# A change to a kernel

A Trainium2 kernel in raw Bass. Each change is traced through the code before it is run; then its result is given, and at the end why.

## The inputs

From the reference program:

~~~python
D_MODEL = 2048
BATCH = 1
SEQ = 256
DEPTH = 1
CHUNK = 64
Q_BLOCK = 128
ROPE_THETA = 10000.0
EPS = 1e-6
MIX_WIDTH = D_MODEL
HEAD_DIM = 128
A_WIDTH = MIX_WIDTH // 2
B_WIDTH = MIX_WIDTH - A_WIDTH
A_HEADS = A_WIDTH // HEAD_DIM
B_HEADS = B_WIDTH // HEAD_DIM
IDX_HEADS = 16
IDX_DIM = 64
TOPK_MAX = 256
SPLITS = (A_WIDTH, A_WIDTH, A_WIDTH, A_WIDTH, IDX_HEADS * IDX_DIM, IDX_DIM, IDX_HEADS,
          B_WIDTH, B_WIDTH, B_WIDTH, B_WIDTH)
N_IN = sum(SPLITS)
DEPTH_2 = 2
N_A = DEPTH_2 // 2
N_B = DEPTH_2 - N_A
POOL_WINDOWS = (2, 4, 8, 16)
N_POOL_GROUPS = len(POOL_WINDOWS)
POOL_GROUP = D_MODEL // N_POOL_GROUPS
N_DIFF_HEADS = D_MODEL // 256
DIFF_HEAD_DIM = D_MODEL // N_DIFF_HEADS // 2
V_HEAD_DIM = 2 * DIFF_HEAD_DIM
ROT_DIM = DIFF_HEAD_DIM // 4
ROPE_THETA_2 = 500000.0
D_FF = -(-8 * D_MODEL // (3 * 256)) * 256
_drawn_inputs = setup_inputs
def setup_inputs(seed=0):
    out = dict(first_inputs(seed))
    for name, value in second_inputs(seed + 1).items():
        if name != "x":
            out[name + "_2"] = value
    return out
def setup_inputs(seed=0):
    import zlib
    import numpy as np
    out = dict(_drawn_inputs(seed))
    spreads = {}
    factors = {'norm_g': 6.629,
     'q_norm_g': 8.0,
     'k_norm_g': 8.0,
     'idx_k_norm_g': 8.0,
     'hgrn_lb_logits': 8.0,
     'hgrn_norm_g': 27.035,
     'lambda_k1_2': 200.0,
     'lambda_k2_2': 200.0,
     'norm_mix_pre_2': 8.0,
     'norm_mix_post_2': 8.0,
     'norm_ffn_pre_2': 6.196,
     'norm_ffn_post_2': 8.0,
     'pool_scale_2': 6.328,
     'kv_norm_2': 8.0,
     'subln_gain_2': 38.973,
     'lambda_q1_2': 8.0}
    for name, (base, spread) in spreads.items():
        noise = np.random.default_rng([zlib.crc32(name.encode()), seed]).standard_normal(out[name].shape)
        drawn = base * np.exp(spread * noise) if base else spread * noise
        out[name] = jnp.asarray(drawn.astype(out[name].dtype))
    for name, factor in factors.items():
        out[name] = (out[name] * factor).astype(out[name].dtype)
    return out
~~~

## The kernel

This version passes the check below. Parts that the changes do not touch are left out, as marked.

~~~python
import numpy as np
import concourse.bass as bass
from concourse import mybir
F32 = mybir.dt.float32
F32R = mybir.dt.float32r
I32 = mybir.dt.int32
ALU = mybir.AluOpType
ACT = mybir.ActivationFunctionType
AX = mybir.AxisListType
P = 128
D = 2048
KT = D // P
T = 256
TT = T // P
HALF = 512
GW = 2 * HALF
SEG = 1024
IDX_D, IDX_H = 64, 16
SMALL = IDX_D + IDX_H
HEADS, HD = 8, 128
# ... lines 21 to 34 left out
RING = 5
HI_SLOTS = 4
SLAB = 2048
# ... lines 38 to 64 left out
class Stage:
    def __init__(self, name, groups, slabs, kt, halves, width, tiles, src, lhs, cols=SLAB, gain=None, k0=0):
        self.name, self.groups, self.slabs, self.kt = name, groups, slabs, kt
        self.halves, self.width, self.tiles = halves, width, tiles
        self.src = src
# ... lines 70 to 73 left out
    def bank(self, t, n):
        return TT * t + n
    def k(self, s, kk):
        return self.k0 + s * self.kt + kk
def build(nc, t_in, out):
    KB = 1024
    base = 8448
    def at(name, shape, kb, dtype=F32):
        return nc.alloc_sbuf_tensor_at(name, shape, dtype, offset=base + int(kb * KB))
    sem = nc.alloc_semaphore
# ... lines 84 to 96 left out
    proj = at("proj", [P, 9, TT, SEG], G0)
    I_Q, A_Q, A_K, A_V, A_G, R_F, R_Q, R_I, R_G = 0, 1, 2, 3, 4, 5, 6, 0, 8
    def slot(i):
        return G0 + 8 * i
    xn0 = at("xn0", [P, TT, D], slot(5))
# ... lines 102 to 110 stand in the diff
    gate_raw = [at(f"gate_raw{i}", [P, SLAB], kb) for i, kb in enumerate((G0 + 79, X1, X0, slot(8), slot(6)))]
    qiT = at("qiT", [P, IDX_H // 2, T], X0)
    relu = at("relu", [P, 2, 2, T], X1)
    sq_out = at("sq_out", [P, SEG], X1 + 4)
    turn_c = at("turn_c", [P, 2, TT, HD], slot(7) + 4)
    turn_s = at("turn_s", [P, 2, TT, HD], slot(7) + 6)
# ... lines 117 to 167 left out
    gcols = at("gcols", [P, 8, KT], S0 + 0.5)
# ... lines 169 to 177 left out
    ones = at("ones", [P, P], S0 + 6.5)
    rows2 = at("rows2", [2 * KT, P], S0 + 7)
    rstd, c_col, lb_col = stats[:, 12:14], at("c_col", [P, KT], S0 + 6.3125), at("lb_col", [P, 2 * HEADS], S0 + 6.375)
    gs, sh = at("gs", [P, KT], S0 + 6.4375), at("sh", [P, KT], S0 + 7.5)
# ... lines 182 to 188 left out
    N_MIX, N_POOL, N_FFN0, N_KV, N_Q, N_FFN1, B_SHIFT, B_SCALE = range(8)
    acc = nc.alloc_psum_tensor("acc", [P, 4, HALF], F32)
    wk = nc.alloc_psum_tensor("wk", [P, 4, HALF], F32)
    def wide(w, cols0, s0=0):
        def src(g, s, part):
# ... lines 194 to 198 left out
    ada_w, w_in = t_in["ada_w"][0], t_in["w_in"][0]
    R0 = 5 * SEG + SMALL
    FIRST = [4 * SEG, 0, SEG, 2 * SEG, 3 * SEG, R0 + SEG]
    FIRST_SEGS = (I_Q, A_Q, A_K, A_V, A_G, R_F)
# ... lines 203 to 221 left out
    S = Stage
    st_q1 = S("quarter1", 3, 2, 2, 2, HALF, 2, wide(w_in, FIRST), h)
    st_q2 = S("quarter2", 3, 2, 2, 2, HALF, 2, wide(w_in, FIRST, 2), h, k0=KT // 4)
    st_first = S("first", 3, 4, 2, 2, HALF, 2, wide(w_in, FIRST[3:]), h)
    st_second = S("second", 6, 4, 2, 2, HALF, 2, wide(w_in, FIRST, 4), h, k0=KT // 2)
# ... lines 227 to 236 left out
    slabs = [(st, g, s) for st in (st_q1, st_q2, st_first) for g in range(st.groups) for s in range(st.slabs)]
    slabs += [(st_second, 0, s) for s in range(4)] + [(st_small, 0, s) for s in range(2)]
    slabs += [(st_second, g, s) for g in range(1, 6) for s in range(4)]
    for st in (st_rest, st_out, st_pool, st_gu[0], st_down[0], st_k, st_q, st_v, st_o, st_gu[1], st_down[1]):
        slabs += [(st, g, s) for g in range(st.groups) for s in range(st.slabs)]
# ... lines 242 to 249 stand in the diff
    GATE_IN = (2, 1, 3, 1, 2, 3, 2, 3, 0, 4, 0, 4, 0, 3, 3, 0)
# ... lines 251 to 260 stand in the diff
        return m
    def gain_k(m, kk):
        st, g, s = slabs[m]
        return 4 * (2 * g + s) + kk if st is st_pool else 2 * s + kk
    def ada_slot(a):
        if a < 4:
            return raw[:, 1 + a]
        if a < N_QUARTER:
            return early_raw[a - 4]
        if a in (11, 12):
            return early_raw[a - 9]
        return ada_raw[ada_ring(a)] if a < N_MOD else gate_raw[GATE_IN[a - N_MOD]]
    def ada_wait(eng, a):
        if a < 4:
            eng.wait_ge(raw_landed[1 + a], 32)
        elif a < N_QUARTER:
            eng.wait_ge(early_landed[a - 4], 32)
        elif a in (11, 12):
            eng.wait_ge(early_landed[a - 9], 64)
        elif a < 11:
            eng.wait_ge(quarter_landed[a - 8], 32)
        elif a < N_MOD:
            eng.wait_ge(ada_landed[ada_ring(a)], 32 * (1 + (a - 13) // 3))
        else:
# ... lines 285 to 291 stand in the diff
        if s == 0 or st is st_pool:
            for t in range(st.tiles):
                for n in ([s] if st is st_pool else range(st.halves)):
                    b = st.bank(t, n)
                    use[st.name, g, b] = used[b]
                    used[b] += 1
                    ends = (t == 1) if st is st_pool else (t == st.tiles - 1 and n == st.halves - 1)
# ... lines 299 to 301 left out
    raw_landed = [sem(f"raw_landed{r}") for r in range(RING)]
    early_landed = [sem(f"early_landed{i}") for i in range(4)]
# ... lines 304 to 307 left out
    ada_added, ada_turned, mod_ready = sem("ada_added"), sem("ada_turned"), sem("mod_ready")
    hi_made = sem("hi_made")
    slab_split = sem("slab_split")
# ... lines 311 to 316 stand in the diff
    gate_b_in, pool_in, post0_in, diff_in, post1_in = (
        sem(n) for n in ("gate_b_in", "pool_in", "post0_in", "diff_in", "post1_in"))
    vec_step, pool_step = sem("vec_step"), sem("pool_step")
    i_turned, small_turned, ik_squares, ik_turned = (
        sem(n) for n in ("i_turned", "small_turned", "ik_squares", "ik_turned"))
    head_squares, head_turned, heads_scaled, k_scaled, small_out = (
        sem(n) for n in ("head_squares", "head_turned", "heads_scaled", "k_scaled", "small_out"))
# ... lines 324 to 328 left out
    x_half, x_back = sem("x_half"), sem("x_back")
    m_rstd_ready = sem("m_rstd_ready")
    x_piece = sem("x_piece")
    bands_ready, pool_rstd = sem("bands_ready"), sem("pool_rstd")
    rstd_ready = sem("rstd_ready")
    xn_parked = sem("xn_parked")
    turned, h_hi_made, h_ready = sem("turned"), sem("h_hi_made"), sem("h_ready")
    g_turned, g_hi_made, g_ready = sem("g_turned"), sem("g_hi_made"), sem("g_ready")
    m_squares = sem("m_squares")
    stored = sem("stored")
    lb_ready, lb_exp, lb_out, ag_silu = sem("lb_ready"), sem("lb_exp"), sem("lb_out"), sem("ag_silu")
# ... lines 340 to 344 left out
        sem(n) for n in ("r_turned", "r_act", "r_forget", "r_keep", "r_log"))
# ... lines 346 to 379 left out
    K_FILLS, Q_FILLS, SCORES, TURNS, NORMS = 10, 1, 3, 5, 13
    D_VALUES_AT = {11: (0, 1), 12: (2,), 13: (3,)}
    def fills_at(stage, n):
        first = (K_FILLS, Q_FILLS)[stage]
# ... lines 384 to 396 left out
    def free_at(st, g, t, n):
        b = st.bank(t, n)
        return acc_free[b], use[st.name, g, b] + 1
    def bank_wait(eng, st, g, t, n):
        b = st.bank(t, n)
        if (st.name, g, b) in done_no:
            eng.wait_ge(acc_done[b], done_no[st.name, g, b])
        elif st is st_pool:
# ... lines 405 to 419 stand in the diff
    def _(sp):
        def const(name, dst):
            a, w = CONSTS[name]
            sp.dma_start(dst, t_in["consts"][:, a:a + w]).then_inc(consts_in, 16)
        const("ident", ident[:])
        sp.dma_start(rows2[0:KT, :], t_in["c"][0].rearrange("(k p) -> k p", p=P)).then_inc(rows_in, 16)
        sp.dma_start(rows2[KT:2 * KT, :], t_in["hgrn_lb_logits"].rearrange("a (k p) -> (a k) p", p=P)).then_inc(rows_in, 16)
        def wait_summed(a):
            if a in PE_ADA:
                sp.wait_ge(ada_taken, PE_ADA.index(a) + 1)
            else:
                sp.wait_ge(ada_added, added(a + 1))
        def ada_fetch(a, landed):
            for part in range(2):
# ... lines 434 to 457 stand in the diff
                sp.wait_ge(slab_used, m - RING + 1)
            for part in range(2):
                src, (a, b), how = st.src(g, s, part)
                if how is None:
                    dst = raw[:, r, a:b]
                elif how == "part":
                    dst = raw[:, r, :].rearrange("p (k h n) -> p k h n", k=2, h=2)[:, :, part, :]
                else:
                    dst = raw[:, r, a:b].rearrange("p (k n) -> p k n", n=how)
                sp.dma_start(dst, src).then_inc(raw_landed[r], 16)
        for t in range(TT):
            for half in range(2):
                c = slice(half * GW, (half + 1) * GW)
                sp.wait_ge((x_half, x_ready)[half], 6 + t + 1)
                sp.dma_start(out[0, t * P:(t + 1) * P, c], x[:, t, c]).then_inc(stored, 16)
        sp.wait_ge(stored, 16 * 2 * TT)
    @block.tensor
    def _(pe):
        def product(st, g, s, tokens=range(TT), between=None):
# ... lines 477 to 479 left out
            if st.lhs is gt:
                pe.wait_ge(g_ready, 2 * FG * (st is st_down[1]) + s + 1)
            w_hi, w_lo = hi[:, m % HI_SLOTS], lo[:, place(m) % RING]
            if st is st_small:
                pe.wait_ge(h_ready, k_end)
                if s == 0:
                    pe.wait_ge(acc_free[0], use[st.name, g, 0])
                o = acc[0:SMALL, 0, 0:T]
                for kk in range(st.kt):
                    k, c = st.k(s, kk), slice(kk * SMALL, (kk + 1) * SMALL)
                    pe.matmul(o, w_hi[:, c], h_hi[:, :, k, :], start=k == 0, stop=False)
                    pe.matmul(o, w_lo[:, c], h_hi[:, :, k, :], start=False, stop=False)
                    mm = pe.matmul(o, w_hi[:, c], h_lo[:, :, k, :], start=False, stop=k == KT - 1)
                mm.then_inc(slab_used, 1)
                return
            for t in tokens:
                if st.lhs is not gt:
                    pe.wait_ge(h_ready, h_needed(st, k_end, t))
# ... lines 498 to 504 stand in the diff
                    for kk in range(st.kt):
                        if between and kk == 0 and n == 1 and st is not st_pool:
                            between()
                        if between and kk == 2:
                            between()
                        if st is st_pool:
                            k, first, last, a = (2 * g + s) * 4 + kk, kk == 0, kk == 3, kk * HALF
# ... lines 512 to 522 stand in the diff
                    elif last:
                        mm.then_inc(acc_done[b], 1)
        def run(st):
            for g in range(st.groups):
                for s in range(st.slabs):
# ... lines 528 to 542 left out
        def first_products(st, turn, banks_read=None, between=None):
# ... lines 544 to 568 left out
        def skewed_end(st, g, between, ahead=2):
            last = range(st.slabs - ahead, st.slabs)
# ... lines 571 to 574 left out
        def skewed_start(st, turn, turned=2):
# ... lines 576 to 588 left out
        pe.wait_ge(consts_in, 16)
        pe.wait_ge(rows_in, 16 * 2)
        pe.transpose(acc[:, 1, 0:2 * KT], rows2[:], ident[0:2 * KT, 0:2 * KT]).then_inc(rows_turned, 1)
# ... lines 592 to 599 stand in the diff
        def turn_xn(i):
            for kk in range(2):
                for t in range(TT):
# ... lines 603 to 643 stand in the diff
        fills.append([ik2[:, t, :] for t in range(TT)])
        for seg in (A_Q, A_K):
            for hp in range(4):
                fills.append([proj[:, seg, t, hh * HD:(hh + 1) * HD] for hh in (2 * hp, 2 * hp + 1) for t in range(TT)])
# ... lines 648 to 653 left out
        def i_scores(j):
            t, pair = j // 8, j % 8
# ... lines 656 to 701 left out
        def r_fill(i):
            seg, hp = (R_F if i < 4 else R_Q), i % 4
            bank = 2 + i % 2 if i < 4 else i % 4
# ... lines 705 to 726 left out
        def r_add(chunks, quad):
            last = 2 * chunks[-1] + quad
            if last < 4:
                pe.wait_ge(r_masked, last + 1)
            else:
                pe.wait_ge(r_state, last - 3)
# ... lines 733 to 740 left out
        def r_sum(i):
# ... lines 742 to 746 left out
            for c in range(4):
                hd = 4 * quad + c
                for half in range(2):
# ... lines 750 to 753 left out
                    ins = pe.matmul(wk[half * 64:half * 64 + 64, i, c * P:(c + 1) * P], r_qs[:, hd, tok:tok + 64],
                                    r_st[n - 1][:, hd, :], start=False, stop=True, skip_group_check=True)
            ins.then_inc(r_summed, 1)
        for m in range(N_FRONT):
            if m == 5:
                product(*slabs[m], (0,))
                second_columns()
                product(*slabs[m], (1,))
# ... lines 762 to 769 stand in the diff
                    ins = pe.transpose(wk[:, 0, t * P:t * P + SMALL], kiT[0:SMALL, t * P:(t + 1) * P],
                                       ident[0:SMALL, 0:SMALL])
# ... lines 772 to 830 left out
        def gate_rows(s):
            if number["out", 0, s] != T_GATE:
                return
            pe.wait_ge(ada_added, added(N_ADA))
# ... lines 835 to 846 left out
        def pool_turn(i):
# ... lines 848 to 851 left out
            for kk in range(4):
# ... lines 853 to 855 left out
                else:
                    pe.matmul(wk[:, i % 4, c:c + P], x_block(k, 1), bands[:, q, 1, P:T], start=kk == 0, stop=False,
                              skip_group_check=True)
# ... lines 859 to 915 left out
        def d_fill(i):
# ... lines 917 to 923 left out
            for c, (hd, t) in enumerate([(hd, t) for hd in (2 * hp, 2 * hp + 1) for t in range(TT)]):
                if i < 8:
                    src = kv[:, hd // 8, t, (hd % 8) * HD:(hd % 8 + 1) * HD]
                else:
                    src = q2[:, t, hd * HD:(hd + 1) * HD]
# ... lines 929 to 996 left out
    def _(act):
        made = [0]
        def conv(m):
            st = slabs[m][0]
            r = place(m) % RING
            act.wait_ge(raw_landed[r], 32 * (m // RING + (2 if r else 1)))
# ... lines 1003 to 1016 left out
        def run(st, evac, post=None):
# ... lines 1018 to 1024 left out
        def split(j, first, last):
            for i in range(first, last):
                t, q = FILLS_OF[j][i]
                act.wait_ge(turned, 8 * j + i + 1)
                dst = ho_hi if j == 5 and q < 2 else h_hi
                act.activation(dst[:, t, 4 * q:4 * q + 4, :], wk[:, i % 4, :].rearrange("p (k c) -> p k c", k=4), ACT.Copy
                               ).then_inc(h_hi_made, 1)
        def split_first(j, st):
            split(j, 0, 4)
            conv_to(number[st.name, 0, 2])
            split(j, 4, 6)
            conv_to(number[st.name, 0, 3])
# ... lines 1037 to 1043 stand in the diff
                src = xnT[:, :, k, :]
                act.activation(h_raw[:, k % 4].rearrange("p (t c) -> p t c", t=TT), src, ACT.Identity,
                               bias=sh[:, k:k + 1], scale=gs[:, k:k + 1])
                act.activation(h_hi[:, :, k, :], src, ACT.Identity,
                               bias=sh[:, k:k + 1], scale=gs[:, k:k + 1]).then_inc(h_hi_made, 1)
# ... lines 1049 to 1061 left out
        act.activation(c_col[:], c_col[:], ACT.Silu).then_inc(c_silu, 1)
# ... lines 1063 to 1067 left out
        for t in range(TT):
            act.activation(xn0[:, t], x[:, t], ACT.Copy, scale=rstd[:, t:t + 1]).then_inc(xn_ready, 1)
        def park(i):
            act.wait_ge(turned, i + 1)
            act.activation(xnT[:, :, 2 * i:2 * i + 2, :], wk[:, i % 4, :].rearrange("p (k t c) -> p t k c", k=2, t=TT), ACT.Copy
                           ).then_inc(xn_parked, 1)
# ... lines 1074 to 1082 left out
        def seg_evac(st, g, seg, func=ACT.Copy):
            for t in range(TT):
                for n in range(2):
# ... lines 1086 to 1091 stand in the diff
        turned_to = [(qiT, 2 * b2) for b2 in range(4)] + [(None, 0)] + [(qT, 2 * hp) for hp in range(4)] + \
                    [(kT, 2 * hp) for hp in range(4)]
        def a_fill_out(i):
            act.wait_ge(a_turned, i + 1)
            d, b = turned_to[i]
            dst = kiT[:] if d is None else d[:, b:b + 2, :].rearrange("p a t -> p (a t)")
            act.activation(dst, wk[:, 2 + i % 2, 0:dst.shape[1]], ACT.Copy).then_inc(a_out_act, 1)
# ... lines 1099 to 1112 left out
        def a_pts(j):
# ... lines 1114 to 1117 left out
            if t == 0:
                src = wk[:, 2, :].rearrange("p (e k q) -> p e k q", e=2, k=2)[:, :, 0, :]
                dst = probsT[:, hp].rearrange("p (e k) q -> p e k q", e=2)[:, :, 0, :]
            else:
                src = wk[:, 2, :]
                dst = probsT[:, hp].rearrange("p c q -> p (c q)")
            act.activation(dst, src, ACT.Copy).then_inc(a_pT, 1)
        def r_fill_out(i):
            hp = i % 4
            act.wait_ge(r_turned, i + 1)
            dst = (r_k if i < 4 else r_qs)[:, 2 * hp:2 * hp + 2, :].rearrange("p a t -> p (a t)")
            act.activation(dst, wk[:, 2 + i % 2 if i < 4 else i % 4, :], ACT.Sigmoid if i < 4 else ACT.Silu).then_inc(r_act, 1)
        def head_sums(seg, t):
            first = 16 * (seg == A_K) + 8 * t
            seg_wait(act, st_second, 1 + (seg == A_K))
            if first:
                act.wait_ge(head_squares, first)
            for hd in range(HEADS):
                act.activation(sq_out[:, hd * HD:(hd + 1) * HD], proj[:, seg, t, hd * HD:(hd + 1) * HD], ACT.Square,
                               accum_out=head_sq[:, first + hd:first + hd + 1]).then_inc(head_squares, 1)
        def k_scale(t):
            act.wait_ge(heads_scaled, 1)
            for hd in range(HEADS):
                v, c = proj[:, A_K, t, hd * HD:(hd + 1) * HD], 16 + 8 * t + hd
                act.activation(v, v, ACT.Copy, scale=head_rstd[:, c:c + 1]).then_inc(k_scaled, 1)
# ... lines 1143 to 1154 stand in the diff
                    seg_evac(st, g, REST_SEGS[g], ACT.Silu if g == 2 else ACT.Copy)
            if m < N_FRONT - 1:
                conv_to(m + 3)
# ... lines 1158 to 1168 left out
            if m == T_AG:
                seg_wait(act, st_second, 4)
                act.activation(proj[:, A_G], proj[:, A_G], ACT.Silu).then_inc(ag_silu, 1)
# ... lines 1172 to 1348 left out
        def k_evac(g, st=st_k, g0=0):
            for t in range(TT):
                b = st.bank(t, 0)
                bank_wait(act, st, g, t, 0)
                act.activation(kv[:, g0 + g, t, 0:HALF], acc[:, b, :], ACT.Copy, scale=rstd[:, t:t + 1]
                               ).then_inc(acc_free[b], 1)
        run(st_k, k_evac)
        def q_evac(g):
            for t in range(TT):
                bank_wait(act, st_q, g, t, 0)
                act.activation(q2[:, t, g * GW:g * GW + HALF], acc[:, st_q.bank(t, 0), :], ACT.Copy,
                               scale=rstd[:, t:t + 1]).then_inc(acc_free[st_q.bank(t, 0)], 1)
# ... lines 1361 to 1376 left out
        def d_fills_out(stage, n):
            for i in fills_at(stage, n):
                if i % 2 == 0:
                    act.wait_ge(d_turned, i + 1)
                    hp = i % 8
                    act.activation((k2T, q2T)[stage][:, 2 * hp:2 * hp + 2, :].rearrange("p a t -> p (a t)"),
                                   wk[:, i % 4, :], ACT.Copy).then_inc(d_out_act, 1)
# ... lines 1384 to 1418 left out
    def _(vec):
        steps = [0]
        made, ada_next = [0], [0]
        def step(ins):
            steps[0] += 1
            ins.then_inc(vec_step, 1)
            vec.wait_ge(vec_step, steps[0])
        def ada(a):
# ... lines 1427 to 1435 stand in the diff
                    vec.wait_ge(ada_added, added(a) + kk)
                    ins = vec.scalar_tensor_tensor(out=dst[:], in0=src, scalar=c_col[:, k:k + 1], in1=dst[:],
                                                   op0=ALU.mult, op1=ALU.add)
                ins.then_inc(ada_added, 1)
# ... lines 1440 to 1444 left out
        def conv(m):
# ... lines 1446 to 1449 left out
            for kk in range(n):
                c, k = slice(kk * w, (kk + 1) * w), gain_k(m, kk)
                vec.wait_ge(hi_made, 2 * m + 2 * kk // n + 1)
# ... lines 1453 to 1463 left out
        def run(st, evac, post=None):
# ... lines 1465 to 1492 left out
        def split_first(j, st, between=None):
# ... lines 1494 to 1500 left out
        def split_modulated(i):
            vec.wait_ge(h_hi_made, 2 * i + 2)
# ... lines 1503 to 1519 stand in the diff
            rsqrt(rstd[:], stats[:, 0:2], D, stats[:, 4:6], stats[:, 6:8])
            vec.sem_inc(rstd_ready, 1)
        vec.wait_ge(rows_turned, 1)
        vec.tensor_copy(c_col[:], acc[:, 1, 0:KT]).then_inc(cols_out, 1)
        step(vec.tensor_copy(lb_col[:], acc[:, 1, KT:2 * KT]))
        vec.wait_ge(c_silu, 1)
        ada_to(1)
        vec.wait_ge(rows_turned, 2)
        step(vec.tensor_copy(gcols[:].rearrange("p a k -> p (a k)"), acc[:, 0, 0:P]))
        step(vec.memset(ones[:], 1.0))
        step(vec.tensor_scalar(gcols[:, B_SCALE, :], gcols[:, B_SCALE, :], 1.0, None, ALU.add))
        ada_to(4)
        vec.wait_ge(x0_squares, TT)
# ... lines 1533 to 1544 stand in the diff
        conv_to(2)
        def tables():
            vec.wait_ge(xn_ready, TT)
# ... lines 1548 to 1567 left out
            vec.tensor_scalar(A[1], A[3], -1.0, float(np.pi / 2), ALU.mult, ALU.add).then_inc(angles_ready, 1)
# ... lines 1569 to 1575 left out
        def lower():
# ... lines 1577 to 1580 left out
            vec.tensor_scalar(omlb, lb, -1.0, 1.0, ALU.mult, ALU.add).then_inc(lb_out, 1)
# ... lines 1582 to 1587 left out
        def i_sum(j):
            t, pair = j // 8, j % 8
# ... lines 1590 to 1672 left out
        def rope_index(v, a, b, heads, t, last):
# ... lines 1674 to 1681 left out
            vec.tensor_tensor(v[:, :, 1, :], a[:, :, 1, :], b[:, :, 0, :], ALU.add).then_inc(last, 1)
# ... lines 1683 to 1694 left out
        def rope_heads(seg, t):
# ... lines 1696 to 1702 left out
            vec.tensor_tensor(v, a, b, ALU.add).then_inc(head_turned, 1)
            vec.wait_ge(head_turned, 2 * i + t + 1)
        def head_scales():
            rsqrt(head_rstd[:], head_sq[:], HD, head_t1[:], head_t2[:])
# ... lines 1707 to 1713 stand in the diff
                        o = proj[:, FIRST_SEGS[g], t, n * HALF:(n + 1) * HALF]
                        bank_wait(vec, st, g, t, n)
                        vec.tensor_tensor(o, acc[:, b, :], o, ALU.add).then_inc(acc_free[b], 1)
# ... lines 1717 to 1722 left out
            if m in T_IROPE:
# ... lines 1724 to 1726 left out
                else:
                    seg_wait(vec, st_second, 0)
# ... lines 1729 to 1740 left out
                head_scales()
            if m == T_LB:
                bounds()
# ... lines 1744 to 1752 stand in the diff
                split_modulated(i + 1)
            if m == T_IFILL:
# ... lines 1755 to 1964 left out
        def k_evac(g, st=st_k, g0=0):
# ... lines 1966 to 2021 left out
        def lam_gains():
            vec.wait_ge(diff_in, 16 * 7)
            step(vec.tensor_tensor(lam4[:, 0:2, :], lam4[:, 0:2, :], lam4[:, 2:4, :], ALU.mult))
            vec.tensor_reduce(lam_s, lam4[:, 0:2, :], AX.X, ALU.add).then_inc(lam_sums, 1)
# ... lines 2026 to 2056 left out
        for t in range(TT):
# ... lines 2058 to 2060 left out
            vec.wait_ge(acc_free[2 * t + 1], use["down1", 1, 2 * t + 1] + 1)
# ... lines 2062 to 2064 left out
    def _(pool):
        steps = [0]
        def step(ins):
            steps[0] += 1
            ins.then_inc(pool_step, 1)
            pool.wait_ge(pool_step, steps[0])
        def early_rows():
            for name, dst in (("inv_freq", inv_freq), ("chunk_causal", chunk_causal), ("chunk_start", chunk_start)):
                a, w = CONSTS[name]
                pool.dma_start(dst[:], t_in["consts"][:, a:a + w]).then_inc(phase_in, 16)
            pool.dma_start(pos_i[:], t_in["positions"].rearrange("b (t p) -> p (b t)", p=P),
                           allow_slow_non_contiguous=True).then_inc(pos_in, 16)
            for name, dst in (("q_norm_g", qn_g), ("k_norm_g", kn_g), ("idx_k_norm_g", ik_g), ("hgrn_norm_g", rn_g)):
                pool.dma_start(dst[:], t_in[name][0:1, :].to_broadcast([P, dst.shape[1]])).then_inc(bc_in, 16)
        for a in range(13, N_MOD):
            pool.wait_ge(ada_added, added(a - 4 if a < N_START else a - 2))
            for part in range(2):
                src, dst = ada_part(a, part)
                pool.dma_start(dst, src).then_inc(ada_landed[ada_ring(a)], 16)
# ... lines 2084 to 2090 stand in the diff
            pool.wait_ge(sem, value)
            for part in range(2):
                src, dst = ada_part(N_MOD + i, part)
                pool.dma_start(dst, src).then_inc(gate_landed[GATE_IN[i]], 16)
        for i, before in enumerate((N_MOD - 3, N_MOD - 2, N_MOD - 1, N_MOD + 1, N_MOD, N_MOD + 2, N_MOD + 4, N_MOD + 5)):
            gate_slab(i, ada_added, added(before + 1))
# ... lines 2097 to 2099 left out
        pool.dma_start(gate[0:1, GW:D], t_in["ada_b"][0:1, 2 * D + GW:3 * D]).then_inc(gate_b_in, 16)
# ... lines 2101 to 2114 left out
        pool.dma_start(pscale[:], t_in["pool_scale_2"][0:1, :].to_broadcast([P, D])).then_inc(pool_in, 16)
        pool.dma_start(gain_g[:], t_in["norm_mix_post_2"][0:1, :].to_broadcast([P, D])).then_inc(pool_in, 16)
# ... lines 2117 to 2123 left out
        pool.dma_start(gain_a[:], t_in["norm_ffn_post_2"][0:1, :].to_broadcast([P, D])).then_inc(post0_in, 16)
        pool.wait_ge(x_ready, 4)
        for name, dst in (("causal", causal[:]), ("rope2", rope2[:].rearrange("p t f -> p (t f)"))):
            a, w = CONSTS[name]
            pool.dma_start(dst, t_in["consts"][:, a:a + w]).then_inc(diff_in, 16)
# ... lines 2129 to 2132 left out
        for buf, rotated, st in ((kv, k2_rotated, st_k), (q2, q2_rotated, st_q)):
            for g in range(2):
                seg_wait(pool, st, g)
                for t in range(TT):
                    part = kv[:, g, t, :] if buf is kv else q2[:, t, g * GW:(g + 1) * GW]
# ... lines 2138 to 2149 left out
        pool.dma_start(gain_g[:], t_in["norm_mix_post_2"][1:2, :].to_broadcast([P, D])).then_inc(mix1_in, 16)
        pool.wait_ge(slab_used, number["gu1", FG - 1, 7] + 1)
        pool.dma_start(gain_a[:], t_in["norm_ffn_post_2"][1:2, :].to_broadcast([P, D])).then_inc(post1_in, 16)
# ... lines 2153 to 2171 left out
~~~

## The check

Each version is built for the chip and then run in the instruction-level simulator with its race detector on. The run must end, and the outputs must be finite and agree with the reference within bounds. A version can fail by a data race, a semaphore race, a deadlock, NaN or inf, wrong values, a read of memory that it has not written, or a refusal by the build. The simulator fills memory that was never written with NaN and refuses most reads of bytes that still belong to an earlier tile.

## Change 1, to the kernel above

~~~diff
--- before.py
+++ after.py
@@ -102,9 +102,7 @@
     tmp1 = at("tmp1", [P, SEG], G0 + 79)
     tmp2 = at("tmp2", [P, SEG], G0 + 83)
     gate = at("gate", [P, D], slot(7))
-    quarter_sum = at("quarter_sum", [P, 4, HALF], slot(7))
-    ada_sum = [quarter_sum[:, 0], quarter_sum[:, 1], quarter_sum[:, 2], quarter_sum[:, 3], tmp1, tmp2,
-               gate[:, 0:GW], gate[:, GW:D]]
+    ada_sum = [gate[:, 0:GW], gate[:, GW:D], tmp1, tmp2, gate[:, 0:GW], gate[:, GW:D]]
     ang = at("ang", [P, 4, TT * 96], X1)
     ada_raw = [at("ada_raw0", [P, SLAB], slot(8)), at("ada_raw1", [P, SLAB], X0), at("ada_raw2", [P, SLAB], X1)]
     early_raw = [at(f"early_raw{i}", [P, SLAB], slot(1 + i)) for i in range(4)]
@@ -242,8 +240,7 @@
     number = {(st.name, g, s): m for m, (st, g, s) in enumerate(slabs)}
     N_SLABS = len(slabs)
     N_FRONT = number["out", 0, 0]
-    ADA_COLS = (0, D, HALF, D + HALF, GW, D + GW, 2 * D, 2 * D + GW)
-    ADA_END = (4, 8, 12, 16, 24, 32, 40, 48)
+    ADA_COLS = (0, HALF, GW, D + GW, 2 * D, 2 * D + GW)
     N_ADA, N_MOD, N_QUARTER, N_START = 48, 32, 8, 16
     PE_ADA = (1, 3)
     GATE_AT = (24, 25, 26, 27, 28, 30, 32, 33, 47, 49, 52, 54, 55, 66, 68, 72)
@@ -251,10 +248,6 @@
     def ada_until(m):
         gates = sum(t <= m for t in GATE_AT)
         return N_MOD + gates if gates else (7, 8, 9, 11, 13, 14, 16)[m] if m < 7 else min(N_START + m - 7, N_MOD)
-    def ada_block(a):
-        return a // 4 if a < N_START else 4 + (a - N_START) // 8
-    def ada_rows(a):
-        return range(4 * (a % 4), 4 * (a % 4) + 4) if a < N_START else range(2 * (a % 8), 2 * (a % 8) + 2)
     def ada_ring(a):
         return (a - 8) % 3 if a < 11 else (a - 13) % 3
     def place(m):
@@ -285,7 +278,7 @@
             i = a - N_MOD
             eng.wait_ge(gate_landed[GATE_IN[i]], 32 * (GATE_IN[:i].count(GATE_IN[i]) + 1))
     def added(a):
-        return sum(len(ada_rows(i)) for i in range(a) if i not in PE_ADA)
+        return 2 * (a - sum(p < a for p in PE_ADA))
     use, done_no = {}, {}
     used, signalled = [0] * 4, [0] * 4
     for st, g, s in slabs:
@@ -311,6 +304,7 @@
     slab_used = sem("slab_used")
     acc_done = [sem(f"acc_done{b}") for b in range(4)]
     acc_free = [sem(f"acc_free{b}") for b in range(4)]
+    acc_loaded = [sem(f"acc_loaded{b}") for b in range(4)]
     consts_in, rows_in, gains_in, x_in, pos_in, bc_in, phase_in = (
         sem(n) for n in ("consts_in", "rows_in", "gains_in", "x_in", "pos_in", "bc_in", "phase_in"))
     m_gained = sem("m_gained")
@@ -405,15 +399,18 @@
             eng.wait_ge(slab_used, number[st.name, g, n] + 1)
         else:
             eng.wait_ge(slab_used, number[st.name, g, st.slabs - 1] + 1)
+    LOADED = [("quarter2", 1), ("quarter2", 2), ("second", 1), ("second", 2), ("second", 3)]
     def seg_wait(eng, st, g):
         for t in range(st.tiles):
             for n in range(st.halves):
                 eng.wait_ge(*free_at(st, g, t, n))
     def ada_part(a, part):
-        n = len(ada_rows(a)) // 2
-        k, c = ada_rows(a)[n * part], ADA_COLS[ada_block(a)]
-        src = ada_w[k * P:(k + n) * P, c:c + GW // n].rearrange("(k p) n -> p k n", p=P)
-        return src, ada_slot(a)[:, part * GW:(part + 1) * GW].rearrange("p (k n) -> p k n", k=n)
+        k, c = 2 * (a % 8) + part, ADA_COLS[a // 8]
+        dst = ada_slot(a)[:, part * GW:(part + 1) * GW]
+        if a >= N_START:
+            return ada_w[k * P:(k + 1) * P, c:c + GW], dst
+        both = ada_w[k * P:(k + 1) * P, 0:2 * D].rearrange("p (e n) -> p e n", e=2)
+        return both[:, :, c:c + HALF], dst.rearrange("p (e n) -> p e n", e=2)
     block = nc.Block()
     block.__enter__()
     @block.sync
@@ -434,24 +431,39 @@
                 src, dst = ada_part(a, part)
                 sp.dma_start(dst, src).then_inc(landed, 16)
         for a in range(4):
+            if a >= 2:
+                ada_wait(sp, a - 2)
             ada_fetch(a, raw_landed[1 + a])
         for a in range(4, N_QUARTER - 1):
+            ada_wait(sp, a - 2)
             ada_fetch(a, early_landed[a - 4])
+        ada_wait(sp, 5)
         for m in range(N_SLABS):
             st, g, s = slabs[m]
             r = place(m) % RING
             if m == 1:
+                ada_wait(sp, 6)
                 ada_fetch(N_QUARTER - 1, early_landed[3])
+                sp.wait_ge(raw_landed[0], 32)
+                sp.wait_ge(early_landed[3], 16)
             if m == 2:
+                ada_wait(sp, N_QUARTER - 1)
                 ada_fetch(8, quarter_landed[0])
+                sp.wait_ge(raw_landed[1], 64)
             if m == 3:
+                ada_wait(sp, 8)
                 for a in (9, 10):
                     sp.wait_ge(xn_ready, a - 8)
                     ada_fetch(a, quarter_landed[a - 8])
+                    sp.wait_ge(raw_landed[2], 64)
+                ada_wait(sp, 9)
             if m == 4:
+                ada_wait(sp, 10)
                 for a in (11, 12):
                     sp.wait_ge(ada_added, added(a - 4))
                     ada_fetch(a, early_landed[a - 9])
+                    sp.wait_ge(raw_landed[3], 64)
+                ada_wait(sp, 11)
             if 1 <= m < RING:
                 wait_summed(m - 1)
             elif m:
@@ -498,7 +510,9 @@
                 for n in ([s] if st is st_pool else range(st.halves)):
                     b = st.bank(t, n)
                     if m == 0:
-                        pe.wait_ge(mod_ready, (1, 2, 2, 2)[b])
+                        pe.wait_ge(mod_ready, (1, 1, 2, 2)[b])
+                    elif s == 0 and (st.name, g) in LOADED:
+                        pe.wait_ge(acc_loaded[b], LOADED.index((st.name, g)) + 1)
                     elif s == 0 or st is st_pool:
                         pe.wait_ge(acc_free[b], use[st.name, g, b])
                     o = acc[:, b, 0:st.width]
@@ -512,11 +526,13 @@
                         else:
                             k, a = st.k(s, kk), (kk * st.halves + n) * st.width
                             first, last = s == 0 and kk == 0, s == st.slabs - 1 and kk == st.kt - 1
+                            first = first and (st.name, g) not in LOADED
                         c = slice(a, a + st.width)
                         l_hi, l_lo = st.lhs(k, t)
-                        pe.matmul(o, l_hi, w_hi[:, c], start=first, stop=False)
-                        pe.matmul(o, l_hi, w_lo[:, c], start=False, stop=False)
-                        mm = pe.matmul(o, l_lo, w_hi[:, c], start=False, stop=last)
+                        loaded = (st.name, g) in LOADED
+                        pe.matmul(o, l_hi, w_hi[:, c], start=first, stop=False, skip_group_check=loaded)
+                        pe.matmul(o, l_hi, w_lo[:, c], start=False, stop=False, skip_group_check=loaded)
+                        mm = pe.matmul(o, l_lo, w_hi[:, c], start=False, stop=last, skip_group_check=loaded)
                     ends_slab = (t == st.tiles - 1) and (st is st_pool or n == st.halves - 1)
                     if ends_slab:
                         mm.then_inc(slab_used, 1)
@@ -592,8 +608,8 @@
         pe.wait_ge(gains_in, 16 * 7)
         pe.transpose(acc[:, 0, 0:P], rows[:], ident[:]).then_inc(rows_turned, 1)
         def ada_columns(block, cols):
-            pe.wait_ge(ada_added, added(ADA_END[block]))
-            for k in range(4 if block < 4 else 8):
+            pe.wait_ge(ada_added, added(8 * (block + 1)))
+            for k in range(GW // P):
                 ins = pe.matmul(cols[:, k:k + 1], ada_sum[block][:, k * P:(k + 1) * P], ones[:, 0:1],
                                 start=True, stop=True)
             ins.then_inc(ada_turned, 1)
@@ -603,41 +619,37 @@
                     b = (kk * TT + t) * P
                     ins = pe.transpose(wk[:, i % 4, b:b + P], xn0_block(2 * i + kk, t), ident[:])
             return ins
-        def ada_direct(a, f):
-            for kk, k in enumerate(ada_rows(a)):
-                b = kk * HALF + f * P
-                ins = pe.matmul(shift_col(f), ada_slot(a)[:, b:b + P], c_col[:, k:k + 1],
-                                start=a == PE_ADA[0] and f == 0 and kk == 0, stop=False, skip_group_check=True)
-            return ins
-        def shift_col(f):
-            return acc[:, 3, f:f + 1]
-        def scale_col(f):
-            return acc[:, 2 - f // 2, f % 2:f % 2 + 1]
+        def quarter_col(banks, e, f):
+            b = 2 * (f // 2) + e
+            return banks[:, b, f % 2:f % 2 + 1]
+        def quarter_columns(block, banks, start):
+            pe.wait_ge(ada_added, added(8 * (block + 1)))
+            for pair in range(2):
+                for e in range(2):
+                    for f in (2 * pair, 2 * pair + 1):
+                        ins = pe.matmul(quarter_col(banks, e, f), ada_sum[block][:, e * HALF + f * P:e * HALF + (f + 1) * P],
+                                        ones[:, 0:1], start=start, stop=True, skip_group_check=not start)
+                ins.then_inc(ada_turned, 1)
         pe.wait_ge(c_silu, 1)
+        pe.wait_ge(ada_added, added(3))
         for a in PE_ADA:
             ada_wait(pe, a)
-            for f in range(4):
-                ins = ada_direct(a, f)
+            for e in range(2):
+                for f in range(4):
+                    for part in range(2):
+                        b = part * GW + e * HALF + f * P
+                        ins = pe.matmul(quarter_col(acc, e, f), ada_slot(a)[:, b:b + P], c_col[:, 2 * a + part:2 * a + part + 1],
+                                        start=a == PE_ADA[0] and f % 2 == 0 and part == 0, stop=False, skip_group_check=True)
             ins.then_inc(ada_taken, 1)
-        pe.wait_ge(ada_added, added(4))
-        for f in range(4):
-            ins = pe.matmul(shift_col(f), ada_sum[0][:, f * P:(f + 1) * P], ones[:, 0:1], start=False, stop=True,
-                            skip_group_check=True)
-        ins.then_inc(ada_turned, 1)
         pe.wait_ge(xn_ready, TT)
         for i in range(8):
             if i >= 4:
                 pe.wait_ge(xn_parked, i - 3)
             turn_xn(i).then_inc(turned, 1)
-        pe.wait_ge(ada_added, added(N_QUARTER))
-        for f in range(4):
-            ins = pe.matmul(scale_col(f), ada_sum[1][:, f * P:(f + 1) * P], ones[:, 0:1], start=True, stop=True)
-            if f % 2:
-                ins.then_inc(ada_turned, 1)
+        quarter_columns(0, acc, False)
         def second_columns():
             pe.wait_ge(xn_parked, 8)
-            ada_columns(2, wk[:, 0, 0:4])
-            ada_columns(3, wk[:, 1, 0:4])
+            quarter_columns(1, wk, True)
         fills = []
         for b2 in range(4):
             fills.append([proj[:, I_Q, t, (2 * b2 + bb) * P:(2 * b2 + bb + 1) * P] for bb in range(2) for t in range(TT)])
@@ -762,8 +774,8 @@
             else:
                 product(*slabs[m])
             if m == T_COLS:
-                ada_columns(4, wk[:, 2, 0:8])
-                ada_columns(5, wk[:, 3, 0:8])
+                ada_columns(2, wk[:, 2, 0:8])
+                ada_columns(3, wk[:, 3, 0:8])
             if m == T_IK - 1:
                 seg_wait(pe, st_small, 0)
                 for t in range(TT):
@@ -1037,7 +1049,7 @@
             split(j, 6, 8)
         def split_modulated(i):
             act.wait_ge(xn_parked, i + 1)
-            act.wait_ge(mod_ready, (1, 2, 3, 3, 4, 4, 4, 4)[i])
+            act.wait_ge(mod_ready, (1, 2, 3, 4, 5, 5, 5, 5)[i])
             if i >= 2:
                 act.wait_ge(h_ready, 2 * (i - 1))
             for k in (2 * i, 2 * i + 1):
@@ -1086,6 +1098,13 @@
                     bank_wait(act, st, g, t, n)
                     act.activation(proj[:, seg, t, n * HALF:(n + 1) * HALF], acc[:, st.bank(t, n), :], func
                                    ).then_inc(acc_free[st.bank(t, n)], 1)
+        def seg_load(st, g, seg):
+            for t in range(TT):
+                for n in range(2):
+                    b = st.bank(t, n)
+                    act.wait_ge(acc_free[b], use[st.name, g, b])
+                    act.activation(acc[:, b, :], proj[:, seg, t, n * HALF:(n + 1) * HALF], ACT.Copy
+                                   ).then_inc(acc_loaded[b], 1)
         def small_evac():
             bank_wait(act, st_small, 0, 0, 0)
             act.activation(kiT[0:SMALL, :], acc[0:SMALL, 0, 0:T], ACT.Copy).then_inc(acc_free[0], 1)
@@ -1143,12 +1162,15 @@
         for m in range(N_FRONT):
             st, g, s = slabs[m]
             if s == st.slabs - 1:
-                if st is st_q1:
+                if st is st_q1 or (st.name, g) in LOADED:
                     seg_evac(st, g, FIRST_SEGS[g])
                 if st is st_first:
                     seg_evac(st, g, FIRST_SEGS[3 + g])
                 if st is st_small:
                     small_evac()
+                    seg_load(st_second, 1, FIRST_SEGS[1])
+                if st in (st_q2, st_second) and g and (st.name, g + 1) in LOADED or st is st_q2 and g == 0:
+                    seg_load(st, g + 1, FIRST_SEGS[g + 1])
                 if st is st_rest:
                     if g >= 1:
                         act.wait_ge(a_scored, 8)
@@ -1427,9 +1449,9 @@
             ada_wait(vec, a)
             if a in (N_MOD, N_MOD + 8):
                 vec.wait_ge(gate_b_in, 16 * (a // 8 - 3))
-            w = SLAB // len(ada_rows(a))
-            for kk, k in enumerate(ada_rows(a)):
-                src, dst = ada_slot(a)[:, kk * w:(kk + 1) * w], ada_sum[ada_block(a)]
+            for kk in range(2):
+                k = 2 * (a % 8) + kk
+                src, dst = ada_slot(a)[:, kk * GW:(kk + 1) * GW], ada_sum[a // 8]
                 if k == 0 and a < N_MOD:
                     ins = vec.tensor_scalar(dst[:], src, c_col[:, k:k + 1], None, ALU.mult)
                 else:
@@ -1503,17 +1525,21 @@
             k = slice(2 * i, 2 * i + 2)
             vec.tensor_tensor(h_lo[:, :, k, :], h_raw[:, 2 * i % 4:2 * i % 4 + 2].rearrange("p k (t c) -> p t k c", t=TT),
                               h_hi[:, :, k, :], ALU.subtract).then_inc(h_ready, 2)
-        def modulation(c, shift_cols, scale_cols, signal):
+        def modulation():
+            c, shift_cols, scale_cols, signal = slice(8, 16), wk[:, 2, 0:8], wk[:, 3, 0:8], 5
             vec.wait_ge(ada_turned, signal)
             step(vec.tensor_tensor(sh[:, c], shift_cols, gcols[:, B_SHIFT, c], ALU.add))
             vec.wait_ge(ada_turned, signal + 1)
             step(vec.tensor_tensor(gs[:, c], scale_cols, gcols[:, B_SCALE, c], ALU.add))
             vec.tensor_tensor(gs[:, c], gs[:, c], gcols[:, N_MIX, c], ALU.mult).then_inc(mod_ready, 1)
-        def first_scales(signal, first, last):
-            vec.wait_ge(ada_turned, signal)
-            for k in range(first, last):
-                ins = vec.tensor_scalar(gs[:, k:k + 1], acc[:, 2 - k // 2, k % 2:k % 2 + 1],
-                                        gcols[:, B_SCALE, k:k + 1], gcols[:, N_MIX, k:k + 1], ALU.add, ALU.mult)
+        def quarter_scales(q, pair, banks):
+            vec.wait_ge(ada_turned, 2 * q + pair + 1)
+            c = slice(4 * q + 2 * pair, 4 * q + 2 * pair + 2)
+            vec.tensor_tensor(sh[:, c], banks[:, 2 * pair, 0:2], gcols[:, B_SHIFT, c], ALU.add)
+            for f in range(2):
+                k = 4 * q + 2 * pair + f
+                ins = vec.tensor_scalar(gs[:, k:k + 1], banks[:, 2 * pair + 1, f:f + 1], gcols[:, B_SCALE, k:k + 1],
+                                        gcols[:, N_MIX, k:k + 1], ALU.add, ALU.mult)
             ins.then_inc(mod_ready, 1)
         def row_scale(j):
             vec.wait_ge(x_squares, 2 * j + 4)
@@ -1533,12 +1559,10 @@
         rsqrt(rstd[:], stats[:, 0:2], D, stats[:, 4:6], stats[:, 6:8])
         vec.sem_inc(rstd0_ready, 1)
         ada_to(N_QUARTER - 1)
-        vec.wait_ge(ada_turned, 1)
-        step(vec.tensor_tensor(sh[:, 0:4], acc[:, 3, 0:4], gcols[:, B_SHIFT, 0:4], ALU.add))
         conv_to(0)
         ada_to(N_QUARTER)
-        first_scales(2, 0, 2)
-        first_scales(3, 2, 4)
+        quarter_scales(0, 0, acc)
+        quarter_scales(0, 1, acc)
         split_modulated(0)
         conv_to(1)
         split_modulated(1)
@@ -1707,7 +1731,7 @@
             vec.tensor_scalar(head_rstd[:, 0:16], head_rstd[:, 0:16], HD ** -0.5, None, ALU.mult).then_inc(heads_scaled, 1)
         for m in range(N_FRONT):
             st, g, s = slabs[m]
-            if (st is st_second or st is st_q2) and s == st.slabs - 1:
+            if (st is st_second or st is st_q2) and s == st.slabs - 1 and (st.name, g) not in LOADED:
                 for t in range(TT):
                     for n in range(2):
                         b = st.bank(t, n)
@@ -1744,9 +1768,10 @@
             if m == T_LB + 3:
                 lower()
             if m == 4:
-                modulation(slice(4, 8), wk[:, 0, 0:4], wk[:, 1, 0:4], 4)
+                quarter_scales(1, 0, wk)
+                quarter_scales(1, 1, wk)
             if m == T_COLS:
-                modulation(slice(8, 16), wk[:, 2, 0:8], wk[:, 3, 0:8], 6)
+                modulation()
             if m in (4, T_COLS, T_COLS + 1):
                 i = 2 if m == 4 else 4 + 2 * (m - T_COLS)
                 split_modulated(i)
@@ -2084,7 +2109,7 @@
             if a == 18:
                 early_rows()
             if a == 22:
-                pool.wait_ge(ada_turned, 5)
+                pool.wait_ge(ada_turned, 4)
                 step(pool.memset(gate[:, 0:GW], 0.0))
                 pool.dma_start(gate[0:1, 0:GW], t_in["ada_b"][0:1, 2 * D:2 * D + GW]).then_inc(gate_b_in, 16)
         def gate_slab(i, sem, value):
~~~

### Trace

1. The hunks in order.
- Buffers: `quarter_sum` goes. `ada_sum` becomes six GW-wide blocks over `gate`, `tmp1`, `tmp2`, `gate`.
- `ADA_COLS`, `added` and `ada_part`: eight steps per block, two k rows per step. Below N_START each row carries a shift half and a scale half.
- New semaphores `acc_loaded[0..3]` and the list `LOADED`.
- SP: pacing waits on `raw_landed`, `early_landed` and `quarter_landed`.
- PE: `mod_ready` gates (1,1,2,2), an `acc_loaded` wait, and `start=False` for loaded groups.
- PE columns: `quarter_col` and `quarter_columns` over acc or wk banks 0-3; T_COLS uses blocks 2 and 3.
- ACT: `split_modulated` counts, `seg_load` (proj to acc), and evacuation of loaded groups.
- DVE: `ada` loop, `quarter_scales`, `modulation`, and no add for loaded groups.
- Pool: the wait on `ada_turned` drops from 5 to 4.

2. Ada sums. Block 0 is a = 0..7, k = 0..15. PE_ADA removes a = 1 and 3. `added(3)` = 2*(3-1) = 4, `added(8)` = 12 and `added(16)` = 28. `k == 0` initialises each block at a = 0, 8, 16, 24. For a < 16 the DMA puts shift at part*GW + 0..511 and scale at part*GW + 512..1023, with c = 0 or HALF. `quarter_columns` reads `e * HALF + f * P`, and the direct products read `part * GW + e * HALF + f * P` against `c_col` column 2a+part. Both agree with that layout.

3. Do the direct products overwrite `rows_turned` data still being read? DVE copies bank 1 and then bank 0 before `ada_to(4)`, and the new PE wait needs 4 increments. The third and fourth come from a = 2, after the gcols copy. That wait closes it.

4. Written bits in the direct products. At a=1, e=0, f=0, part=0 has `start=True` on bank 0 and writes column 0. Part 1 adds. f=1 is `start=False` on column 1, whose bit was cleared, so it overwrites. f=2 starts bank 2, and e=1 does the same for banks 1 and 3. At a=3 everything adds, and `quarter_columns(0, acc, False)` adds `ada_sum[0]`. These are correct sums.

5. Counts of `ada_turned`: quarter 0 gives 1, 2; quarter 1 gives 3, 4; T_COLS gives 5, 6. `quarter_scales` waits for 2q+pair+1 and `modulation` for 5 and 6. `mod_ready` becomes 1, 2, 3, 4, 5, matching ACT's (1,2,3,4,5,5,5,5). PE slab 0 overwrites banks 0,1 after 1 and banks 2,3 after 2. `quarter_scales(0, pair)` reads banks 2*pair and 2*pair+1, so no bank is shared.

6. Does quarter 1 on wk banks 2,3 meet the T_COLS columns? T_COLS waits for `added(24)`. DVE reads the quarter columns at m=4, and `ada_until` reaches 24 only at m=15. DVE's strict FIFO puts the read first. Pool's memset of `gate[:, 0:GW]` needs `ada_turned` 4, after both quarter blocks were read. What happens to the other half of gate is partly in left-out lines.

7. SP pacing. `raw_landed[1]` reaches 32 with ada 0 and 64 with slab 1, issued before the wait at m=2. `raw_landed[2]` and `[3]` behave the same. No value is waited for before its DMA is issued. One value stands out: `sp.wait_ge(early_landed[3], 16)`, after both parts of a=7 were issued with 16 each. The Trainium skill's DMA page says that with two DMAs in flight on one semaphore, a lower count may mix their engine increments. Does anything consume data on that count? Only SP issue order follows; the consumer uses `eng.wait_ge(early_landed[a - 4], 32)`. No data depends on it. A strict semaphore check could still object to it, so the point stays open as a risk.

8. Load order. `LOADED` has indices 0..4 and PE waits for index+1. ACT loads q2 g1 after q2 g0, q2 g2 after q2 g1, second g1 after small, then second g2 and g3 after their predecessors. `and g and ... or` gives no extra load: at second g0 `g` is 0, and at g3 the pair ("second", 4) is absent. Each load waits for `acc_free[b]` at the use count of its own group, and PE waits for the load. In q2 g0, DVE frees the banks without needing a later ACT instruction in the printed lines. No cycle appears.

9. Operands: ACT reads fp32 SBUF and writes fp32 PSUM, which is legal. `proj[:, seg]` holds the earlier K part for segs 1, 2 (quarter1, then quarter2) and seg 3 (`first`). Loading replaces the DVE add only if the products truly accumulate on ACT's data.

10. Do they accumulate? The Trainium skill's PSUM page states that ScalarE writes do not change the written bits; a matmul without start adds where the bit is set and overwrites where it is clear. For q2 g1, the last user of each bank is q2 g0, whose `start=True` product and followers write all 512 columns on 128 partitions. All bits are set, so q2 g1 and q2 g2 add correctly.

11. Second g1. The slab order is `(st_second, 0, s)` x4, `(st_small, 0, s)` x2, then `(st_second, g, s)` from g=1. Banks 1, 2 and 3 were last written fully by second g0, so their bits are set. Bank 0 was last written by small: `o = acc[0:SMALL, 0, 0:T]`, with `start=k == 0`. That is 80 partitions and 256 columns. The start clears the whole 2 KiB bank on the touched quadrants, partitions 0-95. The small products then set bits only for columns 0-255.

12. After `small_evac()`, `seg_load(st_second, 1, FIRST_SEGS[1])` puts A_Q's partial sum for t=0, n=0 into all of bank 0. It sets no bits. PE's first product then runs with `start=False`, because `first = first and (st.name, g) not in LOADED`. In columns 256-511 of partitions 0-95 the bits are clear, so it overwrites. Later products add to that. K tiles 0-7 are lost there; only tiles 8-15 remain.

13. Does a line restore the sum? DVE's add is now skipped for loaded groups, and ACT's `seg_evac` copies acc over proj. Nothing else rewrites those bits between small and second g1: the transposes after small target `wk`. So A_Q for tokens 0-95, columns 256-511 (heads 2 and 3), is finite and wrong. Head normalisation rescales the vector but cannot restore the missing half of K.

14. Groups second g2 and g3 use bank 0 after g1 wrote all 512 columns, so every bit is set and they add correctly. The damage is confined to A_Q.

15. Weighing. The lost partial sum is certain on every schedule and feeds the attention scores of two heads for 96 tokens. The partial-count wait on `early_landed[3]` comes earlier but guards no data and is only a possible objection. The forecast is finite outputs outside the bounds.

Verdict before the run: it gives wrong values (chance of passing: 13 in 100).

### Result

The version failed with a semaphore race.

~~~text
SemaphoreRace: SP (I-188) waits for semaphore $108 early_landed3 >= 16, which can be met by SP (I-184) (incremented it to 16) and also by SP (I-185) (incremented it to 32): on hardware the wait may pass after either.
~~~

## Trying a fix

Step 7 noted this wait. The two SP increments, I-184 and I-185, are the halves of step 7's a = 7, giving `early_landed3` 16 and 32; only 32 counts both. The patch also mends the written-bits fault of steps 11 to 13, in `LOADED`.

~~~diff
--- before.py
+++ after.py
@@ -400,5 +400,5 @@
         else:
             eng.wait_ge(slab_used, number[st.name, g, st.slabs - 1] + 1)
-    LOADED = [("quarter2", 1), ("quarter2", 2), ("second", 1), ("second", 2), ("second", 3)]
+    LOADED = [("quarter2", 1), ("quarter2", 2), ("second", 2), ("second", 3)]
     def seg_wait(eng, st, g):
         for t in range(st.tiles):
@@ -446,5 +446,5 @@
                 ada_fetch(N_QUARTER - 1, early_landed[3])
                 sp.wait_ge(raw_landed[0], 32)
-                sp.wait_ge(early_landed[3], 16)
+                sp.wait_ge(early_landed[3], 32)
             if m == 2:
                 ada_wait(sp, N_QUARTER - 1)
@@ -1169,5 +1169,4 @@
                 if st is st_small:
                     small_evac()
-                    seg_load(st_second, 1, FIRST_SEGS[1])
                 if st in (st_q2, st_second) and g and (st.name, g + 1) in LOADED or st is st_q2 and g == 0:
                     seg_load(st, g + 1, FIRST_SEGS[g + 1])
~~~

At 32 both parts of a = 7 are counted, and a = 12 adds more only after the wait. Group 1 of `second` again starts its banks afresh and is added by the vector engine, so the cleared bits in bank 0 no longer matter; the four remaining loads follow full-bank writes. The new risk is the scalar engine waiting on that addition before loading group 2, plus races hidden behind the first message. A pass is more likely than not. Chance of passing: 66 in 100.

The patched version passed the check.

The patched version, not run on a chip, passed: the semaphore race is gone and no other fault showed. The wait for 32 cures the race but gives up the overlap of the second half of a = 7 with slab 1's fetch, and makes the same wait at m == 2 redundant. Dropping ("second", 1) gives up one of five loaded groups. No run tested that hunk alone, so its need is not proven.

## Why change 1 failed

The checker requires that a counted wait name one set of increments. An uncounted increment is safe when it is ordered after the wait, or after the increments that the wait counted. Two DMAs in flight on one semaphore give neither order. Before the change the printed waits on this semaphore took full totals, 32 or 64. On a chip the early pass would harm no data and only shift when SP issues its next DMAs (not run).

The trace in hindsight. Step 7 reached the right line and saw two increments of 16 behind it. It then tested only whether data depended on the count and left the rest as a risk, which step 15 reduced to "only a possible objection". The stated check lists a semaphore race as a failure of its own, apart from data races and wrong values. The body of `ada_fetch`, with `for part in range(2)` and one semaphore, settled it on paper. Step 15 ranked by damage to outputs instead of by what is met first: this wait stands at m == 1, long before second g1.

The fault of steps 11 to 13 is separate, and no run showed it. It follows from the PSUM rule of step 10. The patched version does not have it, since `LOADED` there no longer holds ("second", 1).

To carry over. When a change adds a pacing wait on a DMA semaphore, list every DMA that adds to it. The wait value must count each one that is ordered neither after the wait nor after the increments that the wait counts; a value that leaves such a DMA out is a semaphore race to this checker even if no data depends on it.
